# A change to a kernel

A Trainium2 kernel in Tile. Each change is traced through the code before it is run; then its result is given, and at the end why.

## The inputs

From the reference program:

~~~python
D_MODEL = 1024
BATCH = 1
SEQ = 1024
DEPTH = 1
ML_HEADS = 4
ML_HEAD_DIM = 256
ML_W = ML_HEADS * ML_HEAD_DIM
ML_CHUNK = 64
SC_W = D_MODEL
CONV_K = 3
SB_HEADS = 16
SB_HEAD_DIM = 64
SB_W = SB_HEADS * SB_HEAD_DIM
SB_BLOCK = 128
N_BRANCH = 3
D_FF = 4 * D_MODEL
EPS = 1e-6
SPLIT_SIZES = (ML_W, ML_W, ML_W, ML_W, ML_HEADS, ML_HEADS,
               SC_W, SC_W, SC_W,
               SB_W, SB_W, SB_W,
               D_MODEL, D_MODEL, D_MODEL)
N_IN = sum(SPLIT_SIZES)
kernel_name = "hybrid_mlstm_shortconv_stickbreaking_block"
_drawn_inputs = setup_inputs
def setup_inputs(seed: int = 0) -> dict:
    key = jax.random.key(seed)
    ks = jax.random.split(key, 16)
    nrm = jax.random.normal
    x = nrm(ks[0], (BATCH, SEQ, D_MODEL), jnp.float32)
    norm_mix_g = 1.0 + 0.02 * nrm(ks[1], (DEPTH, D_MODEL), jnp.float32)
    w_in = nrm(ks[2], (DEPTH, D_MODEL, N_IN), jnp.float32) * D_MODEL ** -0.5
    b_if = jnp.concatenate([
        0.1 * nrm(ks[3], (DEPTH, ML_HEADS), jnp.float32),
        jnp.linspace(3.0, 6.0, ML_HEADS, dtype=jnp.float32)[None, :]
        + 0.1 * nrm(ks[4], (DEPTH, ML_HEADS), jnp.float32)], axis=-1)
    ml_norm_g = 1.0 + 0.02 * nrm(ks[5], (DEPTH, ML_W), jnp.float32)
    conv_w = nrm(ks[6], (DEPTH, CONV_K, SC_W), jnp.float32) * CONV_K ** -0.5
    w_ml_proj = nrm(ks[7], (DEPTH, ML_W, D_MODEL), jnp.float32) * ML_W ** -0.5
    w_sc_proj = nrm(ks[8], (DEPTH, SC_W, D_MODEL), jnp.float32) * SC_W ** -0.5
    w_sb_proj = nrm(ks[9], (DEPTH, SB_W, D_MODEL), jnp.float32) * SB_W ** -0.5
    w_out = nrm(ks[10], (DEPTH, D_MODEL, D_MODEL), jnp.float32) * D_MODEL ** -0.5
    norm_mlp_g = 1.0 + 0.02 * nrm(ks[11], (DEPTH, D_MODEL), jnp.float32)
    w_up = nrm(ks[12], (DEPTH, D_MODEL, D_FF), jnp.float32) * D_MODEL ** -0.5
    w_down = nrm(ks[13], (DEPTH, D_FF, D_MODEL), jnp.float32) * D_FF ** -0.5
    norm_final_g = 1.0 + 0.02 * nrm(ks[14], (D_MODEL,), jnp.float32)
    return {"x": x, "norm_mix_g": norm_mix_g, "w_in": w_in, "b_if": b_if,
            "ml_norm_g": ml_norm_g, "conv_w": conv_w, "w_ml_proj": w_ml_proj,
            "w_sc_proj": w_sc_proj, "w_sb_proj": w_sb_proj, "w_out": w_out,
            "norm_mlp_g": norm_mlp_g, "w_up": w_up, "w_down": w_down,
            "norm_final_g": norm_final_g}
def setup_inputs(seed=0):
    import zlib
    import numpy as np
    out = dict(_drawn_inputs(seed))
    spreads = {}
    factors = {'ml_norm_g': 6.076, 'norm_mlp_g': 3.568, 'norm_final_g': 2.872}
    for name, (base, spread) in spreads.items():
        noise = np.random.default_rng([zlib.crc32(name.encode()), seed]).standard_normal(out[name].shape)
        drawn = base * np.exp(spread * noise) if base else spread * noise
        out[name] = __import__('jax').numpy.asarray(drawn.astype(out[name].dtype))
    for name, factor in factors.items():
        out[name] = (out[name] * factor).astype(out[name].dtype)
    return out
~~~

## The kernel

This version passes the check below. Parts that the changes do not touch are left out, as marked.

~~~python
from collections import deque
from contextlib import ExitStack
import concourse.bass as bass
import concourse.tile as tile
from concourse import mybir
from concourse.masks import make_identity
from concourse._compat import with_exitstack
F32 = mybir.dt.float32
F32R = mybir.dt.float32r
AF = mybir.ActivationFunctionType
ALU = mybir.AluOpType
PSUM = bass.MemoryType.PSUM
DRAM = bass.MemoryType.DRAM
P = 128
S = 1024
D = 1024
KO = D // P
FF = 4096
EPS = 1e-6
GW = 516
WW = 1056
WP = WW // 2
C_Q, C_K, C_V, C_O = 0, 1024, 2048, 3072
C_SCB, C_SCC, C_SCU = 4104, 5128, 6152
C_SBQ, C_SBK, C_SBV = 7176, 8200, 9224
C_GML, C_GSC, C_GSB = 10248, 11272, 12296
N_R, N_F = 64, 23
N_RAW, N_HI, N_LO, N_SM = 2, 5, 5, 160
GROUPS = ((0, 1), (2, 3), (4, 5, 6, 7))
AHEAD = 2000
NSC = 8
# ... lines 32 to 50 left out
):
    nc = tc.nc
    x, out = x[0], out[0]
    w_in, w_out, w_up, w_down = w_in[0], w_out[0], w_up[0], w_down[0]
    w_ml_proj, w_sc_proj, w_sb_proj = w_ml_proj[0], w_sc_proj[0], w_sb_proj[0]
    cp = ctx.enter_context(tc.tile_pool(name="cp", bufs=1))
    pp = ctx.enter_context(tc.tile_pool(name="pp", bufs=1, space=PSUM))
    dr = ctx.enter_context(tc.tile_pool(name="dr", bufs=1, space=DRAM))
    owner = {}
    class Ring:
        def __init__(self, tiles, tag):
            self.tag, self.tiles = tag, list(tiles)
            self.free = deque(tiles)
            for t in tiles:
                owner[id(t)] = self
        def get(self):
            assert self.free, self.tag
            return self.free.popleft()
        def carve(self, tag, n):
            return Ring([self.get() for _ in range(n)], tag)
        def absorb(self, *rings):
            for r in rings:
                for t in r.tiles:
                    owner[id(t)] = self
                self.free.extend(r.free)
    def free(*ts):
        for t in ts:
            owner[id(t)].free.append(t)
    def ring(pool, tag, n, shape, dt):
        return Ring([pool.tile(shape, dt, tag=f"{tag}{i}", name=f"{tag}{i}") for i in range(n)], tag)
    ring_r = ring(cp, "gr", N_R, [P, GW], F32R)
    ring_f = ring(cp, "gf", N_F, [P, GW], F32)
    ring_wr = ring(cp, "wr", N_RAW, [P, WW], F32)
# ... lines 84 to 87 left out
    def g(name):
        return rings[name].get()
    def plan(base, **counts):
        for n, c in counts.items():
            rings[n] = base.carve(n, c)
    def unplan(base, *names):
        base.absorb(*[rings.pop(n) for n in names])
    smalls = cp.tile([P, N_SM], F32, tag="smalls", name="smalls")
    small_at = [0]
    def small(n=1):
        o = small_at[0] if small_at[0] + n <= N_SM else 0
        small_at[0] = o + n
        return smalls[:, o:o + n]
    def f32(ap):
        return ap.bitcast(F32)
    mm = nc.tensor.matmul
    def mm3(ps, lh, ll, rh, rl, start, stop, chain=False):
        mm(ps, lh, rh, start=start, stop=False, skip_group_check=chain)
        mm(ps, lh, rl, start=False, stop=False, skip_group_check=chain)
        mm(ps, ll, rh, start=False, stop=stop, skip_group_check=chain)
    def split(hi, lo, src, scale=None):
        if scale is None:
            nc.scalar.activation(hi, src, AF.Copy)
            nc.vector.tensor_tensor(lo, src, f32(hi), ALU.subtract)
        else:
            nc.scalar.activation(hi, src, AF.Copy, scale=scale)
            nc.vector.scalar_tensor_tensor(lo, src, scale, f32(hi), ALU.mult, ALU.subtract)
    def load_split(src, k, parts):
        raw = ring_wr.get()
        n = k * src.shape[-1]
        dst = raw[:, :n]
        nc.sync.dma_start(dst if k == 1 else dst.rearrange("p (k c) -> p k c", k=k), src)
        w = n // len(parts)
        for i, (hi, lo) in enumerate(parts):
            split(hi[:, :w], lo[:, :w], raw[:, i * w:(i + 1) * w])
        free(raw)
    def load_w(w, k0, k, c0, n, kp):
        parts = [(ring_wh.get(), ring_wl.get()) for _ in range(k // kp)]
        load_split(w[k0 * P:(k0 + k) * P, c0:c0 + n].rearrange("(k p) c -> p k c", p=P), k, parts)
        return parts
    def dense_ws(w, c0, rhs, evac):
        parts = load_w(w, 0, KO, c0, P, 4)
# ... lines 130 to 138 left out
        for p in parts:
            free(*p)
    def dense_as(c0, n, evac, order=range(8), parts=None):
        parts = parts or load_w(w_in, 0, 4, c0, n, 2) + load_w(w_in, 4, 4, c0, n, 2)
        for tt in order:
# ... lines 144 to 155 left out
    ident = cp.tile([P, P], F32, tag="ident", name="ident")
    make_identity(nc, ident)
    gmix = cp.tile([P, KO], F32, tag="gmix", name="gmix")
    gml = cp.tile([P, KO], F32, tag="gml", name="gml")
    cw = cp.tile([P, 3, KO], F32, tag="cw", name="cw")
    bif = cp.tile([P, 8], F32, tag="bif", name="bif")
    mhalf = cp.tile([P, 4], F32, tag="mhalf", name="mhalf")
    one_c = cp.tile([P, 1], F32, tag="one_c", name="one_c")
    nc.vector.memset(mhalf, -0.5)
    nc.vector.memset(one_c, 1.0)
    def rstd_of(dst, ssq, n, w=1):
        ms = small(4)
        nc.vector.tensor_scalar(ms[:, :w], ssq, 1.0 / n, EPS, ALU.mult, ALU.add)
        nc.gpsimd.tensor_tensor(dst, ms[:, :w], mhalf[:, :w], ALU.pow)
    plan(banks, tp=2)
    hT = [[None, None] for _ in range(KO)]
    xs = [None] * 8
    def load_x(tt):
        xs[tt] = [ring_f.get(), ring_f.get()]
        for c in range(2):
            eng = nc.scalar if c and tt == 0 else nc.sync
            eng.dma_start(xs[tt][c][:, :512], x[tt * P:(tt + 1) * P, c * 512:(c + 1) * 512])
# ... lines 178 to 191 left out
        for tt in grp:
# ... lines 193 to 220 left out
        for tt in grp:
            free(*xs[tt])
    yml_d = [dr.tile([P, S], F32, tag=f"yml{i}", name=f"yml{i}") for i in range(8)]
    ysc_d = [dr.tile([P, S], F32, tag=f"ysc{i}", name=f"ysc{i}") for i in range(8)]
    ysb_d = [dr.tile([P, S], F32, tag=f"ysb{i}", name=f"ysb{i}") for i in range(8)]
    mb_d = [dr.tile([4, 512], F32, tag=f"mb{i}", name=f"mb{i}") for i in range(2)]
    dec_d = dr.tile([4, 4], F32, tag="decd", name="decd")
    colq = cp.tile([P, 8, 4, 4], F32, tag="colq", name="colq")
    decb = cp.tile([P, 4, 4], F32, tag="decb", name="decb")
    gcol = cp.tile([P, 8, 8], F32, tag="gcol", name="gcol")
# ... lines 231 to 278 left out
        def ev_o(tt, ps):
            if tt % 2 == 0:
                st["e"][tt // 2] = g("e")
            e = st["e"][tt // 2][:, (tt % 2) * 256:(tt % 2 + 1) * 256]
            if h == 3:
                nc.vector.tensor_tensor(gcol[:, tt, :], ps[:, 256:264], bif, ALU.add)
            nc.vector.tensor_scalar(e, ps[:, 0:256], -1.0, 87.0, ALU.mult, ALU.min)
            nc.scalar.activation(e, e, AF.Exp)
# ... lines 287 to 289 left out
        def ev_q(j):
            def f(th, ps):
                hi, lo = g("q"), g("q")
                split(hi[:, :512], lo[:, :512], ps)
                st["q"][j][th] = (hi, lo)
            return f
        def ev_k(j):
            def f(th, ps):
                k = g("k32")
                hi, lo = g("k"), g("k")
                nc.scalar.activation(k[:, :512], ps, AF.Copy, scale=0.0625)
                split(hi[:, :512], lo[:, :512], k[:, :512])
                st["k"][j][th] = (hi, lo)
                st["k32"][j][th] = k
            return f
        def ev_v(tt, ps):
            v = g("v")
            split(v[:, 0:256], v[:, 258:514], ps[:, :256])
            nc.gpsimd.memset(f32(v[:, 256:257]), 1.0)
            nc.gpsimd.memset(f32(v[:, 257:258]), 0.0)
            nc.gpsimd.memset(f32(v[:, 514:516]), 0.0)
            st["v"][tt] = v
# ... lines 312 to 436 left out
    def sb_v(j4):
        vt = [None] * 8
        def ev(tt, ps):
            v = g("V")
            v4 = v[:, 0:512].rearrange("p (a b d) -> p a b d", a=2, b=4)
            p4 = ps[:, 0:256].rearrange("p (a b d) -> p a b d", a=2, b=2)
            split(v4[:, :, 0::3, :], v4[:, :, 1:3, :], p4)
            vt[tt] = v
        dense_as(C_SBV + j4 * 256, 256, ev, range(7, -1, -1))
        return vt
    def sb_qk(p):
        Q = [[None, None], [None, None]]
        T = [[None, None] for _ in range(4)]
        def ev_q(th, ps):
            a, b = g("Q"), g("Q")
            A, B = slice(0, 64), slice(64, 128)
            r = slice(0, 512)
            nc.scalar.activation(a[A, r], ps[A, :], AF.Copy)
            nc.scalar.activation(b[B, r], ps[B, :], AF.Copy)
            nc.vector.tensor_tensor(a[B, r], ps[A, :], f32(a[A, r]), ALU.subtract)
            nc.vector.tensor_tensor(b[A, r], ps[B, :], f32(b[B, r]), ALU.subtract)
            Q[0][th], Q[1][th] = a, b
        def ev_k(th, ps):
            t1, t2, t3, t4 = [g("T") for i in range(4)]
            A, B = slice(0, 64), slice(64, 128)
# ... lines 462 to 557 left out
    BANK = (0, 2, 0, 1, 0, 1, 0)
    FIRST = (True, True, False, True, False, False, False)
    ORDER = (0, 3, 2, 1, 4, 5, 6)
    def move(src, dst, n=None):
        ts = [src.free.popleft() for _ in range(len(src.free) if n is None else n)]
        for t in ts:
            owner[id(t)] = dst
        dst.tiles.extend(ts)
        dst.free.extend(ts)
        return ts
    def pool_tt(dst, a, b, op):
        nc.gpsimd.tensor_tensor(dst[:, :512], a[:, :512], b[:, :512], op)
    def left(get, a11, a12, a21, a22):
        s1, s2, s3, s4 = [get() for _ in range(4)]
        pool_tt(s1, a21, a22, ALU.add)
        pool_tt(s2, s1, a11, ALU.subtract)
        pool_tt(s3, a11, a21, ALU.subtract)
        pool_tt(s4, a12, s2, ALU.subtract)
        return (a11, a12, s2, s1, s3, s4, a22), (s1, s2, s3, s4)
    def right(get, b11, b12, b21, b22):
        t1, t2, t3, t4 = [get() for _ in range(4)]
        pool_tt(t1, b12, b11, ALU.subtract)
        pool_tt(t2, b22, t1, ALU.subtract)
        pool_tt(t3, b22, b12, ALU.subtract)
        pool_tt(t4, b21, t2, ALU.subtract)
        return (b11, b21, t2, t1, t3, b22, t4), (t1, t2, t3, t4)
    def blocks_load(w, c0, get):
        a = [[None, None], [None, None]]
        for k in range(2):
            for n in range(2):
                q = get()
                a[n][k] = q
                nc.sync.dma_start(q[:, :512].rearrange("p (k c) -> p k c", k=4),
                                  w[k * 512:(k + 1) * 512, c0 + n * P:c0 + (n + 1) * P]
                                  .rearrange("(k p) c -> p k c", p=P))
        return a
    def w_part(wts, src):
        wh, wl = wts.get(), wts.get()
        split(wh[:, :512], wl[:, :512], src[:, :512])
        return wh, wl
    t_d = [[dr.tile([P, 512], F32, tag=f"td{i}_{k}", name=f"td{i}_{k}") for k in range(4)] for i in range(4)]
    def sums_h(k, ring):
        b11, b12, b21, b22 = [ring.get() for _ in range(4)]
        for t, (hi, lo) in zip((b11, b12, b21, b22), (hT[k][0], hT[k][1], hT[4 + k][0], hT[4 + k][1])):
            pool_tt(t, f32(hi), f32(lo), ALU.add)
        for i, (d, p, q) in enumerate(((b11, b12, b11), (b12, b22, b12), (b22, b22, b11), (b21, b21, b22))):
            pool_tt(d, p, q, ALU.subtract)
            nc.sync.dma_start(t_d[i][k], d[:, :512])
        free(b11, b12, b21, b22)
    def sc_unit(ct):
        cs, zs = [None, None], [None, None]
        def ev_c(th, ps):
            cs[th] = g("sc")
            nc.scalar.activation(cs[th][:, :512], ps, AF.Copy)
        def ev_u(th, ps):
            z = g("sc")
            zs[th] = z
            if th == 0:
                nc.gpsimd.memset(z[:, 0:2], 0.0)
            else:
                nc.gpsimd.tensor_copy(z[:, 0:2], zs[0][:, 512:514])
            nc.vector.tensor_tensor(z[:, 2:514], cs[th][:, :512], ps, ALU.mult)
            t = cs[th]
            nc.vector.tensor_scalar(t[:, :512], z[:, 2:514], cw[:, 2, ct:ct + 1], None, ALU.mult)
            nc.vector.scalar_tensor_tensor(t[:, :512], z[:, 1:513], cw[:, 1, ct:ct + 1], t[:, :512], ALU.mult, ALU.add)
            nc.vector.scalar_tensor_tensor(t[:, :512], z[:, 0:512], cw[:, 0, ct:ct + 1], t[:, :512], ALU.mult, ALU.add)
            if th == 1:
                free(*zs)
        def ev_b(th, ps):
            t = cs[th]
            nc.vector.tensor_tensor(t[:, :512], t[:, :512], ps, ALU.mult)
            nc.sync.dma_start(ysc_d[ct][:, th * 512:(th + 1) * 512], t[:, :512])
            free(t)
        return [(C_SCC + ct * P, ev_c), (C_SCU + ct * P, ev_u), (C_SCB + ct * P, ev_b)]
    def free_all(a):
        for r in a:
            for hl in r:
                free(*hl)
    merged = [[None, None] for _ in range(KO)]
    mhl = [[None, None] for _ in range(KO)]
    sg_d = [[[dr.tile([P, 512], F32, tag=f"sg{b}_{i}_{t}", name=f"sg{b}_{i}_{t}") for t in range(2)] for i in range(KO)]
            for b in range(3)]
    plan(banks, acc=2, z=2, av=2)
    plan(ring_r, q=8, k=8, v=8, ph=4, ks=2, C=2)
    plan(ring_f, e=4, k32=4, nmb=2, C32=1, ft=8, sc=4)
    for h in (3, 0, 1, 2):
        st = ml_proj(h)
        with tc.high_priority(offset=AHEAD):
            ml_attn(h, st)
        sums_h(h, rings["sc"])
    unplan(ring_r, "q", "k", "v", "ph", "ks", "C")
    unplan(ring_f, "e", "k32", "nmb", "C32", "ft")
    plan(ring_r, Q=6, T=10, V=8, ah=8)
    plan(ring_f, u=6, be=10, yo=2, avt=1)
    conv = [u for ct in range(NSC) for u in sc_unit(ct)]
    vt = None
    for p in range(8):
        if p % 2 == 0:
            vt = sb_v(p // 2)
        Q, T = sb_qk(p)
        with tc.high_priority(offset=AHEAD):
            sb_attn(p, Q, T, vt)
        if p % 2 == 1:
            free(*vt[::-1])
        for c0, ev in conv[len(conv) * p // 8:len(conv) * (p + 1) // 8]:
            dense_ws(w_in, c0, hT, ev)
    for ct in range(2):
        def ev_g(th, ps):
            t = g("sc")
            nc.scalar.activation(t[:, :512], ps, AF.Sigmoid)
            nc.sync.dma_start(sg_d[0][ct][th], t[:, :512])
            free(t)
        dense_ws(w_in, C_GML + ct * P, hT, ev_g)
    unplan(ring_r, "Q", "T", "V", "ah")
    unplan(ring_f, "u", "be", "yo", "avt", "sc")
    unplan(banks, "z", "av", "acc", "tp")
    plan(banks, p=8)
    hB = [None] * 7
    hB[0], hB[1], hB[5] = [hT[k][0] for k in range(4)], [hT[4 + k][0] for k in range(4)], [hT[4 + k][1] for k in range(4)]
    for i, d in ((3, 0), (2, 2), (4, 1), (6, 3)):
        hB[i] = []
        for k in range(4):
            hi, lo = ring_r.get(), ring_r.get()
            nc.sync.dma_start(f32(lo[:, :512]), t_d[d][k])
            nc.scalar.activation(hi[:, :512], f32(lo[:, :512]), AF.Copy)
            nc.vector.tensor_tensor(lo[:, :512], f32(lo[:, :512]), f32(hi[:, :512]), ALU.subtract)
            hB[i].append((hi, lo))
    quarters = Ring([t[:, o:o + 512] for t in ring_wr.tiles for o in (0, 528)], "q")
    own_q = move(ring_f, quarters, 4)
    wts = Ring(ring_wh.tiles + ring_wl.tiles, "wts")
    for k in range(4):
        free(*hT[k][1])
    own_w = move(ring_r, wts)
    def unit(c0, off=0, last=None):
        a = blocks_load(w_in, c0, quarters.get)
        parts, made = left(ring_f.get, a[0][0], a[0][1], a[1][0], a[1][1])
        bank = [None] * 3
        s = {}
        o = slice(off, off + 512)
        for i in ORDER:
            wh, wl = w_part(wts, parts[i])
            if FIRST[i]:
                bank[BANK[i]] = g("p")
            ps = bank[BANK[i]]
            for k in range(4):
                ks = slice(k * P, (k + 1) * P)
                rh, rl = hB[i][k]
                mm3(ps, wh[:, ks], wl[:, ks], rh[:, :512], rl[:, :512], FIRST[i] and k == 0, k == 3, True)
            free(wh, wl)
            if i in (0, 2, 3):
                s[i] = ring_f.get()
                nc.scalar.activation(s[i][:, o], ps, AF.Copy)
            elif i == 6:
                s[6] = ring_f.get()
                nc.scalar.activation(s[6][:, o], ps, last or AF.Copy)
                free(ps)
            else:
                j = {1: 0, 4: 3, 5: 2}[i]
                nc.vector.tensor_tensor(s[j][:, o], s[j][:, o], ps, ALU.add)
                if i != 4:
                    free(ps)
        free(*made, *[q for r in a for q in r])
        return [[s[0], s[2]], [s[6], s[3]]]
    def conv_units(ct):
        cs = unit(C_SCC + ct * P, 2)
        us = unit(C_SCU + ct * P)
        for n in range(2):
            for th in range(2):
                z, t = cs[n][th], us[n][th][:, :512]
                if th == 0:
                    nc.gpsimd.memset(z[:, 0:2], 0.0)
                else:
                    nc.gpsimd.tensor_copy(z[:, 0:2], cs[n][0][:, 512:514])
                nc.vector.tensor_tensor(z[:, 2:514], z[:, 2:514], t, ALU.mult)
                nc.vector.tensor_scalar(t, z[:, 2:514], cw[:, 2, ct + n:ct + n + 1], None, ALU.mult)
                nc.vector.scalar_tensor_tensor(t, z[:, 1:513], cw[:, 1, ct + n:ct + n + 1], t, ALU.mult, ALU.add)
                nc.vector.scalar_tensor_tensor(t, z[:, 0:512], cw[:, 0, ct + n:ct + n + 1], t, ALU.mult, ALU.add)
            free(*cs[n])
        bs = unit(C_SCB + ct * P)
        for n in range(2):
            for th in range(2):
                t = bs[n][th][:, :512]
                nc.gpsimd.tensor_tensor(t, t, us[n][th][:, :512], ALU.mult)
                nc.sync.dma_start(ysc_d[ct + n][:, th * 512:(th + 1) * 512], t)
            free(*us[n], *bs[n])
    for ct in range(NSC, KO, 2):
        conv_units(ct)
    for b, c0 in enumerate((C_GML, C_GSC, C_GSB)):
        for ct in range(2 if b == 0 else 0, KO, 2):
            sg = unit(c0 + ct * P, 0, AF.Sigmoid)
            for n, th in ((0, 0), (1, 1), (0, 1), (1, 0)):
                v = sg[n][th][:, :512]
                if (n, th) != (1, 0):
                    nc.scalar.activation(v, v, AF.Sigmoid)
                nc.sync.dma_start(sg_d[b][ct + n][th], v)
            free(*sg[0], *sg[1])
    for i in ORDER:
        for hl in hB[i]:
            free(*hl)
    for t in own_w:
        wts.free.remove(t)
        owner[id(t)] = ring_r
        ring_r.free.append(t)
    for t in own_q:
        quarters.free.remove(t)
        owner[id(t)] = ring_f
        ring_f.free.append(t)
    ring_wh = Ring(ring_wh.tiles, "wh")
    ring_wl = Ring(ring_wl.tiles, "wl")
    unplan(banks, "p")
    plan(banks, acc=6, tp=2)
    def branch(b, w, yd):
        y = []
        for ko in range(KO):
            y.append([(ring_r.get(), ring_r.get()) for _ in range(2)])
            for th in range(2):
                hi, lo = y[ko][th]
                nc.sync.dma_start(f32(lo[:, :512]), yd[ko][:, th * 512:(th + 1) * 512])
                nc.scalar.activation(hi[:, :512], f32(lo[:, :512]), AF.Copy)
                nc.vector.tensor_tensor(lo[:, :512], f32(lo[:, :512]), f32(hi[:, :512]), ALU.subtract)
        for ct in range(KO):
            sg = [ring_f.get() for _ in range(2)]
            for th in range(2):
                nc.sync.dma_start(sg[th][:, :512], sg_d[b][ct][th])
            def ev_p(th, ps):
                s = sg[th][:, :512]
                nc.vector.tensor_tensor(s, s, ps, ALU.mult)
                if b == 0:
                    merged[ct][th] = sg[th]
                    return
                m = merged[ct][th][:, :512]
                nc.vector.tensor_tensor(m, m, s, ALU.add)
                free(sg[th])
            dense_ws(w, ct * P, y, ev_p)
        free_all(y)
    branch(0, w_ml_proj, yml_d)
    branch(1, w_sc_proj, ysc_d)
    branch(2, w_sb_proj, ysb_d)
    def load_rows(w, r0):
        res = [(g("wd"), g("wd")) for _ in range(2)]
        load_split(w[r0:r0 + P, :], 1, res)
        return res
    x1_d = [[dr.tile([P, 512], F32, tag=f"x1{i}_{c}", name=f"x1{i}_{c}") for c in range(2)] for i in range(8)]
    WHOLE = (0, 1, 6)
    gd = [[[dr.tile([P, 2, 2, 256], F32, tag=f"gd{j}_{i}_{h}", name=f"gd{j}_{i}_{h}") for h in range(1 if i in WHOLE else 2)]
           for i in range(7)] for j in range(FF // 512)]
    gmlp = cp.tile([P, KO], F32, tag="gmlp", name="gmlp")
    ssq = gcol[:, :, 0:2]
    rs2 = gcol[:, :, 4]
    nc.sync.dma_start(gmlp, norm_mlp_g[0].rearrange("(k p) -> p k", p=P))
    plan(ring_r, mh=32, wd=32)
    wo = []
    for ko in range(KO):
        for th in range(2):
            hi, lo = g("mh"), g("mh")
            m = merged[ko][th]
            split(hi[:, :512], lo[:, :512], m[:, :512])
            free(m)
            mhl[ko][th] = (hi, lo)
        if ko > 0:
            wo.append(load_rows(w_out, (ko - 1) * P))
    wo.append(load_rows(w_out, D - P))
    quarters = Ring([t[:, o:o + 512] for t in ring_wr.tiles for o in (0, 528)], "q")
    wts = Ring(ring_wh.tiles + ring_wl.tiles, "wts")
    def operand(ring, srcs):
        hl = [(ring.get(), ring.get()) for _ in srcs]
        for (hi, lo), src in zip(hl, srcs):
            split(hi[:, :512], lo[:, :512], src[:, :512])
        return hl
    h2 = [[None] * KO for _ in range(2)]
    hB = [None] * 7
    t1 = [None] * 4
    def sums23(o, eng):
        for k in range(4):
            eng.tensor_tensor(t1[k][:, o], h2[1][4 + k][:, o], t1[k][:, o], ALU.subtract)
        for k in range(4):
            eng.tensor_tensor(h2[1][k][:, o], h2[1][4 + k][:, o], h2[1][k][:, o], ALU.subtract)
    for c in range(2):
        for tt in range(8):
            th, tl = divmod(tt, 4)
            sl = slice(tl * P, (tl + 1) * P)
            if tl == 0:
                for k in range(4):
                    h2[th][c * 4 + k] = ring_f.get()
            xt = ring_f.get()
            nc.sync.dma_start(xt[:, :512], x[tt * P:(tt + 1) * P, c * 512:(c + 1) * 512])
            ps = g("acc")
            for ko in range(KO):
                lh, ll = mhl[ko][th]
                rh, rl = wo[ko][c]
                mm3(ps, lh[:, sl], ll[:, sl], rh[:, :512], rl[:, :512], ko == 0, ko == KO - 1)
            nc.vector.tensor_tensor(xt[:, :512], xt[:, :512], ps, ALU.add)
            nc.scalar.dma_start(x1_d[tt][c], xt[:, :512])
            pt = g("tp")
            for k in range(4):
                nc.tensor.transpose(pt[:, k * P:(k + 1) * P], xt[:, k * P:(k + 1) * P], ident)
            for k in range(4):
                nc.scalar.activation(h2[th][c * 4 + k][:, sl], pt[:, k * P:(k + 1) * P], AF.Copy,
                                     scale=gmlp[:, c * 4 + k:c * 4 + k + 1])
            free(pt)
            nc.scalar.activation(ps, xt[:, :512], AF.Square, accum_out=ssq[:, tt, c:c + 1])
            free(ps, xt)
            if c == 1 and tt == 3:
                for ko in range(KO):
                    free(*mhl[ko][0])
                hB[1] = operand(rings["mh"], h2[0][4:])
            if c == 1 and tt in (5, 6):
                sums23(slice(0, 256) if tt == 5 else slice(256, 384), nc.gpsimd)
            if c == 1 and tl == 0 and th == 0:
                ua = blocks_load(w_up, 0, quarters.get)
                ul = left(ring_f.get, ua[0][0], ua[0][1], ua[1][0], ua[1][1])
                first = [w_part(wts, ul[0][i]) for i in range(5)]
                free(*ua[0], ua[1][0], *ul[1][:3])
        if c == 0:
# ... lines 872 to 874 left out
            for k in range(4):
                t1[k] = ring_f.get()
                pool_tt(t1[k], h2[1][k], h2[0][k], ALU.subtract)
                free(h2[0][k])
            hB[3] = operand(rings["wd"], t1)
    for ko in range(KO):
        free(*wo[ko][1], *mhl[ko][1])
    unplan(ring_r, "mh", "wd")
    def up_operand(i):
        if i == 2:
            sums23(slice(384, 512), nc.vector)
            hB[2] = operand(ring_r, t1)
        elif i == 4:
            hB[4] = operand(ring_r, h2[1][:4])
            free(*h2[1][:4])
        elif i == 5:
            hB[5] = operand(ring_r, h2[1][4:])
            free(*h2[1][4:])
        elif i == 6:
            t4 = h2[0][4:]
            for k in range(4):
                pool_tt(t4[k], t4[k], t1[k], ALU.subtract)
            free(*t1)
            hB[6] = operand(ring_r, t4)
            free(*t4)
    unplan(banks, "acc", "tp")
    plan(banks, p=8)
    def up_tail(u, s):
        parts, made = left(ring_f.get, s[0], s[6], s[2], s[3])
        for i in (0, 1, 6, 3, 2, 4, 5):
            d = [t[:, :, u % 2, :] for t in gd[u // 2][i]]
            v = parts[i][:, :512]
            if i in WHOLE:
                nc.sync.dma_start(d[0], v.rearrange("p (a c) -> p a c", a=2))
                continue
            hi, lo = gts.get(), gts.get()
            split(hi[:, :512], lo[:, :512], v)
            for dd, t in zip(d, (hi, lo)):
                nc.sync.dma_start(dd, f32(t[:, :512]).rearrange("p (a c) -> p a c", a=2))
            free(hi, lo)
        free(*made, *s.values())
    NU = FF // 256
    for u in range(NU):
        if u == 0:
            a, (parts, made) = ua, ul
        else:
            a = blocks_load(w_up, 2 * u * P, quarters.get)
            parts, made = left(ring_f.get, a[0][0], a[0][1], a[1][0], a[1][1])
        bank = [None] * 3
        s = {}
        for i in (0, 3, 1, 2, 4, 5, 6) if u == 0 else ORDER:
            wh, wl = first[i] if u == 0 and i < 5 else w_part(wts, parts[i])
            if hB[i] is None:
                up_operand(i)
            if FIRST[i]:
                bank[BANK[i]] = g("p")
            ps = bank[BANK[i]]
            for k in range(4):
                ks = slice(k * P, (k + 1) * P)
                rh, rl = hB[i][k]
                mm3(ps, wh[:, ks], wl[:, ks], rh[:, :512], rl[:, :512], FIRST[i] and k == 0, k == 3, True)
            free(wh, wl)
            if i in (0, 2, 3):
                s[i] = ring_f.get()
                nc.scalar.activation(s[i][:, :512], ps, AF.Copy)
            elif i == 6:
                s[6] = ring_f.get()
                nc.scalar.activation(s[6][:, :512], ps, AF.Relu)
                free(ps)
            else:
                j = {1: 0, 4: 3, 5: 2}[i]
                nc.vector.tensor_tensor(s[j][:, :512], s[j][:, :512], ps, ALU.add)
                if i != 4:
                    free(ps)
            if i in (1, 4, 5, 6):
                v = s[{1: 0, 4: 3, 5: 2, 6: 6}[i]][:, :512]
                if i != 6:
                    nc.scalar.activation(v, v, AF.Relu)
                nc.scalar.activation(v, v, AF.Square)
        if u == 0:
            free(made[3], a[1][1])
            own_q = move(ring_f, quarters, 6)
            gts = Ring([], "gts")
            move(ring_r, gts, 6)
            move(ring_r, wts)
        else:
            free(*made, *[q for r in a for q in r])
        if u == NU // 2:
            for tt in range(8):
                ss = small()
                nc.vector.tensor_tensor(ss, ssq[:, tt, 0:1], ssq[:, tt, 1:2], ALU.add)
                rs = small()
                rstd_of(rs, ss, D)
                nc.vector.tensor_tensor(rs2[:, tt:tt + 1], rs, rs, ALU.mult)
        if u < NU - 1:
            up_tail(u, s)
    for t in own_q:
        quarters.tiles.remove(t)
        quarters.free.remove(t)
        owner[id(t)] = ring_f
        ring_f.free.append(t)
    for i in ORDER:
        for hl in hB[i]:
            free(*hl)
    move(ring_r, wts)
    x1 = {}
    def finish(tt):
        sq = small(2)
        for c in range(2):
            scr = ring_f.get()
            nc.scalar.activation(scr[:, :512], x1[tt, c][:, :512], AF.Square, accum_out=sq[:, c:c + 1])
            free(scr)
        ss = small()
        nc.vector.tensor_tensor(ss, sq[:, 0:1], sq[:, 1:2], ALU.add)
        rs = small()
        rstd_of(rs, ss, D)
        for c in range(2):
            v = x1[tt, c][:, :512]
            if c == 0 or tt in (6, 7):
                nc.vector.scalar_tensor_tensor(v, v, rs, gf[c][:, :512], ALU.mult, ALU.mult)
            else:
                nc.scalar.activation(v, v, AF.Copy, scale=rs)
                nc.gpsimd.tensor_tensor(v, v, gf[c][:, :512], ALU.mult)
            (nc.scalar if tt == 7 and c else nc.sync).dma_start(out[tt * P:(tt + 1) * P, c * 512:(c + 1) * 512], v)
    NJ = FF // 512
    def down_raw(j, k):
        if j == 0 and k == 1:
            b = [[ring_f.get(), ring_f.get()] for _ in range(2)]
            for r in range(2):
                f0 = (j * 4 + k * 2 + r) * P
                for c in range(2):
                    nc.sync.dma_start(b[r][c][:, :512], w_down[f0:f0 + P, c * 512:(c + 1) * 512])
            return b, [t for r in b for t in r]
        raw = [ring_wr.get(), ring_wr.get()]
        for r in range(2):
            f0 = (j * 4 + k * 2 + r) * P
            nc.sync.dma_start(raw[r][:, :1024], w_down[f0:f0 + P, :])
        return [[raw[r][:, c * 512:(c + 1) * 512] for c in range(2)] for r in range(2)], raw
    def down_left(j, tp, i):
        hi, lo = wts.get(), wts.get()
        src = [t[:, tp].rearrange("p k c -> p (k c)") for t in gd[j][i]]
        if i in WHOLE:
            nc.sync.dma_start(f32(lo[:, :512]), src[0])
            nc.scalar.activation(hi[:, :512], f32(lo[:, :512]), AF.Copy)
            nc.vector.tensor_tensor(lo[:, :512], f32(lo[:, :512]), f32(hi[:, :512]), ALU.subtract)
        else:
            nc.sync.dma_start(f32(hi[:, :512]), src[0])
            nc.sync.dma_start(f32(lo[:, :512]), src[1])
        return hi, lo
    for j in range(NJ):
        wB = [[None, None] for _ in range(7)]
        gl = [None] * 7
        if j == 0:
            blocks, held = [], []
            for k in range(2):
                b, raw = down_raw(j, k)
                parts, made = right(ring_f.get, b[0][0], b[0][1], b[1][0], b[1][1])
                blocks.append(parts)
                held += [*raw, *made]
            for i in ORDER:
                gl[i] = down_left(j, 0, i)
                for k in range(2):
                    wB[i][k] = w_part(wts, blocks[k][i])
            free(*held)
        else:
            for k in range(2):
                b, raw = down_raw(j, k)
                parts, made = right(ring_f.get, b[0][0], b[0][1], b[1][0], b[1][1])
                for i in range(7):
                    wB[i][k] = w_part(wts, parts[i])
                free(*raw, *made)
        if j == NJ - 1:
            gf = [ring_f.get() for _ in range(2)]
            for c in range(2):
                nc.sync.dma_start(gf[c][:, :512], norm_final_g.unsqueeze(0)[:, c * 512:(c + 1) * 512].broadcast_to([P, 512]))
        for tp in range(2):
            if j or tp:
                for i in ORDER:
                    gl[i] = down_left(j, tp, i)
            bank = [[None] * 3 for _ in range(2)]
            for i in ORDER:
                for t in range(2):
                    if FIRST[i]:
                        bank[t][BANK[i]] = g("p")
                    ps = bank[t][BANK[i]]
                    for k in range(2):
                        o = slice(k * 256 + t * P, k * 256 + (t + 1) * P)
                        rh, rl = wB[i][k]
                        mm3(ps, gl[i][0][:, o], gl[i][1][:, o], rh[:, :512], rl[:, :512], FIRST[i] and k == 0, k == 1, True)
                    tl = tp * 2 + t
                    tt, c = ((tl, 0), (tl, 0), (tl, 1), (4 + tl, 1), (4 + tl, 1), (tl, 1), (4 + tl, 0))[i]
                    r2 = rs2[:, tt:tt + 1]
                    if (tt, c) not in x1:
                        x1[tt, c] = ring_f.get()
                        nc.scalar.activation(x1[tt, c][:, :512], ps, AF.Copy, scale=r2)
                    elif i in (0, 3):
                        sn = ring_f.get()
                        acc = x1[tt, c][:, :512]
                        nc.scalar.activation(sn[:, :512], ps, AF.Copy, scale=r2)
                        nc.gpsimd.tensor_tensor(acc, acc, sn[:, :512], ALU.add)
                        free(sn)
                    else:
                        acc = x1[tt, c][:, :512]
                        nc.vector.scalar_tensor_tensor(acc, ps, r2, acc, ALU.mult, ALU.add)
                    if i in (1, 5, 6):
                        free(ps)
                    if 1 <= j <= 4 and i == 2 * (j - 1) % 7:
                        xr = ring_f.get()
                        v = (tl + 4 * (j // 3), j % 2)
                        nc.sync.dma_start(xr[:, :512], x1_d[v[0]][v[1]])
                        acc = x1[v][:, :512]
                        nc.gpsimd.tensor_tensor(acc, acc, xr[:, :512], ALU.add)
                        free(xr)
                    if j == NJ - 1 and i in (5, 6):
                        finish(tl if i == 5 else 4 + tl)
                free(*gl[i])
            if j == 0 and tp == 0:
                up_tail(NU - 1, s)
                move(gts, wts)
        for i in ORDER:
            free(*wB[i][0], *wB[i][1])
_INS = ["x", "norm_mix_g", "w_in", "b_if", "ml_norm_g", "conv_w", "w_ml_proj", "w_sc_proj",
        "w_sb_proj", "w_out", "norm_mlp_g", "w_up", "w_down", "norm_final_g"]
_OUTS = [((1, 1024, 1024), "float32")]
def kernel(**inputs):
    import numpy as _np
    import concourse.bacc as _bacc
    import concourse.tile as _tile
    from concourse import mybir as _mybir
    from concourse.bass_utils import run_bass_kernel_spmd as _run
    nc = _bacc.Bacc("TRN2", target_bir_lowering=False, num_devices=1)
    arrays, args = {}, []
    for name in _INS:
        a = _np.ascontiguousarray(inputs[name])
        arrays[f"in_{name}_dram"] = a
        args.append(nc.dram_tensor(f"in_{name}_dram", a.shape, _mybir.dt.from_np(a.dtype), kind="ExternalInput").ap())
    for i, (shape, dtype) in enumerate(_OUTS):
        dt = _mybir.dt.from_np(_np.dtype(dtype))
        args.append(nc.dram_tensor(f"out_{i}_dram", shape, dt, kind="ExternalOutput").ap())
    with _tile.TileContext(nc, schedule_with_timeline_sim=True) as tc:
        hybrid_block_kernel(tc, *args)
    r = _run(nc, [arrays], core_ids=[0])
    got = tuple(r.results[0][f"out_{i}_dram"] for i in range(len(_OUTS)))
    return got[0]
~~~

## The check

Each version is built for the chip and then run in the instruction-level simulator with its race detector on. The run must end, and the outputs must be finite and agree with the reference within bounds. A version can fail by a data race, a semaphore race, a deadlock, NaN or inf, wrong values, a read of memory that it has not written, or a refusal by the build. The simulator fills memory that was never written with NaN and refuses most reads of bytes that still belong to an earlier tile. Tile gives a tile its slot at its first write; tiles of one tag take their slots in the order in which the code first writes them, while other ready work may be reordered; a deadlock over slots is found when the kernel is built. The race detector takes semaphore waits and drains, with what follows from them, as order. Queue order serves between TensorE's matmuls and transposes, except in the row-tile case below; on another engine it does not order a compute instruction's write after an earlier compute instruction's read, whatever the distance. It also counts as data races, when nothing orders them, two engines on one PSUM bank and 32-partition quadrant, reads included; two matmuls from different row tiles of one tiling mode into one bank and quadrant; and two Pool instructions in which different Q7 cores both read or both write the same 16 partitions, the cores being counted from each operand's start partition. A wait on an engine's compute instruction covers its earlier compute instructions. Most reads of SBUF or PSUM bytes last written under another tensor's name are refused, padding included.

## Change 1, to the kernel above

~~~diff
--- before.py
+++ after.py
@@ -629,6 +629,19 @@
             nc.sync.dma_start(ysc_d[ct][:, th * 512:(th + 1) * 512], t[:, :512])
             free(t)
         return [(C_SCC + ct * P, ev_c), (C_SCU + ct * P, ev_u), (C_SCB + ct * P, ev_b)]
+    NJ = FF // 512
+    wt_d = [[[dr.tile([P, 512], F32, tag=f"wt{i}_{j}_{k}", name=f"wt{i}_{j}_{k}") for k in range(2)] for j in range(NJ)]
+            for i in range(4)]
+    def sums_down(j, k):
+        b11, b12, b21, b22 = [ring_f.get() for _ in range(4)]
+        for r, row in enumerate(((b11, b12), (b21, b22))):
+            f0 = (j * 4 + k * 2 + r) * P
+            for c in range(2):
+                nc.sync.dma_start(row[c][:, :512], w_down[f0:f0 + P, c * 512:(c + 1) * 512])
+        for i, (d, p, q) in enumerate(((b11, b12, b11), (b12, b22, b12), (b22, b22, b11), (b21, b21, b22))):
+            pool_tt(d, p, q, ALU.subtract)
+            nc.sync.dma_start(wt_d[i][j][k], d[:, :512])
+        free(b11, b12, b21, b22)
     def free_all(a):
         for r in a:
             for hl in r:
@@ -742,6 +755,7 @@
             free(*us[n], *bs[n])
     for ct in range(NSC, KO, 2):
         conv_units(ct)
+    todo = [(j, k) for j in range(NJ) for k in range(2)]
     for b, c0 in enumerate((C_GML, C_GSC, C_GSB)):
         for ct in range(2 if b == 0 else 0, KO, 2):
             sg = unit(c0 + ct * P, 0, AF.Sigmoid)
@@ -751,6 +765,9 @@
                     nc.scalar.activation(v, v, AF.Sigmoid)
                 nc.sync.dma_start(sg_d[b][ct + n][th], v)
             free(*sg[0], *sg[1])
+            for _ in range(2 if len(todo) > 8 else 1):
+                if todo:
+                    sums_down(*todo.pop(0))
     for i in ORDER:
         for hl in hB[i]:
             free(*hl)
@@ -798,9 +815,7 @@
         load_split(w[r0:r0 + P, :], 1, res)
         return res
     x1_d = [[dr.tile([P, 512], F32, tag=f"x1{i}_{c}", name=f"x1{i}_{c}") for c in range(2)] for i in range(8)]
-    WHOLE = (0, 1, 6)
-    gd = [[[dr.tile([P, 2, 2, 256], F32, tag=f"gd{j}_{i}_{h}", name=f"gd{j}_{i}_{h}") for h in range(1 if i in WHOLE else 2)]
-           for i in range(7)] for j in range(FF // 512)]
+    gd = [[dr.tile([P, 2, 2, 256], F32, tag=f"gd{j}_{i}", name=f"gd{j}_{i}") for i in range(7)] for j in range(NJ)]
     gmlp = cp.tile([P, KO], F32, tag="gmlp", name="gmlp")
     ssq = gcol[:, :, 0:2]
     rs2 = gcol[:, :, 4]
@@ -902,16 +917,7 @@
     def up_tail(u, s):
         parts, made = left(ring_f.get, s[0], s[6], s[2], s[3])
         for i in (0, 1, 6, 3, 2, 4, 5):
-            d = [t[:, :, u % 2, :] for t in gd[u // 2][i]]
-            v = parts[i][:, :512]
-            if i in WHOLE:
-                nc.sync.dma_start(d[0], v.rearrange("p (a c) -> p a c", a=2))
-                continue
-            hi, lo = gts.get(), gts.get()
-            split(hi[:, :512], lo[:, :512], v)
-            for dd, t in zip(d, (hi, lo)):
-                nc.sync.dma_start(dd, f32(t[:, :512]).rearrange("p (a c) -> p a c", a=2))
-            free(hi, lo)
+            nc.sync.dma_start(gd[u // 2][i][:, :, u % 2, :], parts[i][:, :512].rearrange("p (a c) -> p a c", a=2))
         free(*made, *s.values())
     NU = FF // 256
     for u in range(NU):
@@ -954,8 +960,6 @@
         if u == 0:
             free(made[3], a[1][1])
             own_q = move(ring_f, quarters, 6)
-            gts = Ring([], "gts")
-            move(ring_r, gts, 6)
             move(ring_r, wts)
         else:
             free(*made, *[q for r in a for q in r])
@@ -966,10 +970,8 @@
                 rs = small()
                 rstd_of(rs, ss, D)
                 nc.vector.tensor_tensor(rs2[:, tt:tt + 1], rs, rs, ALU.mult)
-        if u < NU - 1:
-            up_tail(u, s)
-    for t in own_q:
-        quarters.tiles.remove(t)
+        up_tail(u, s)
+    for t in own_q[:4]:
         quarters.free.remove(t)
         owner[id(t)] = ring_f
         ring_f.free.append(t)
@@ -996,103 +998,77 @@
                 nc.scalar.activation(v, v, AF.Copy, scale=rs)
                 nc.gpsimd.tensor_tensor(v, v, gf[c][:, :512], ALU.mult)
             (nc.scalar if tt == 7 and c else nc.sync).dma_start(out[tt * P:(tt + 1) * P, c * 512:(c + 1) * 512], v)
-    NJ = FF // 512
-    def down_raw(j, k):
-        if j == 0 and k == 1:
-            b = [[ring_f.get(), ring_f.get()] for _ in range(2)]
-            for r in range(2):
-                f0 = (j * 4 + k * 2 + r) * P
-                for c in range(2):
-                    nc.sync.dma_start(b[r][c][:, :512], w_down[f0:f0 + P, c * 512:(c + 1) * 512])
-            return b, [t for r in b for t in r]
-        raw = [ring_wr.get(), ring_wr.get()]
-        for r in range(2):
-            f0 = (j * 4 + k * 2 + r) * P
-            nc.sync.dma_start(raw[r][:, :1024], w_down[f0:f0 + P, :])
-        return [[raw[r][:, c * 512:(c + 1) * 512] for c in range(2)] for r in range(2)], raw
+    def down_right(j, k, i):
+        q = quarters.get()
+        if i in (0, 1, 5):
+            f0 = (j * 4 + k * 2 + (i > 0)) * P
+            c = 512 if i == 5 else 0
+            nc.sync.dma_start(q[:, :512], w_down[f0:f0 + P, c:c + 512])
+        else:
+            nc.sync.dma_start(q[:, :512], wt_d[{3: 0, 4: 1, 2: 2, 6: 3}[i]][j][k])
+        hl = w_part(wts, q)
+        free(q)
+        return hl
     def down_left(j, tp, i):
         hi, lo = wts.get(), wts.get()
-        src = [t[:, tp].rearrange("p k c -> p (k c)") for t in gd[j][i]]
-        if i in WHOLE:
-            nc.sync.dma_start(f32(lo[:, :512]), src[0])
-            nc.scalar.activation(hi[:, :512], f32(lo[:, :512]), AF.Copy)
-            nc.vector.tensor_tensor(lo[:, :512], f32(lo[:, :512]), f32(hi[:, :512]), ALU.subtract)
-        else:
-            nc.sync.dma_start(f32(hi[:, :512]), src[0])
-            nc.sync.dma_start(f32(lo[:, :512]), src[1])
+        nc.sync.dma_start(f32(lo[:, :512]), gd[j][i][:, tp].rearrange("p k c -> p (k c)"))
+        nc.scalar.activation(hi[:, :512], f32(lo[:, :512]), AF.Copy)
+        nc.vector.tensor_tensor(lo[:, :512], f32(lo[:, :512]), f32(hi[:, :512]), ALU.subtract)
         return hi, lo
-    for j in range(NJ):
-        wB = [[None, None] for _ in range(7)]
-        gl = [None] * 7
-        if j == 0:
-            blocks, held = [], []
-            for k in range(2):
-                b, raw = down_raw(j, k)
-                parts, made = right(ring_f.get, b[0][0], b[0][1], b[1][0], b[1][1])
-                blocks.append(parts)
-                held += [*raw, *made]
-            for i in ORDER:
-                gl[i] = down_left(j, 0, i)
-                for k in range(2):
-                    wB[i][k] = w_part(wts, blocks[k][i])
-            free(*held)
-        else:
-            for k in range(2):
-                b, raw = down_raw(j, k)
-                parts, made = right(ring_f.get, b[0][0], b[0][1], b[1][0], b[1][1])
-                for i in range(7):
-                    wB[i][k] = w_part(wts, parts[i])
-                free(*raw, *made)
-        if j == NJ - 1:
-            gf = [ring_f.get() for _ in range(2)]
-            for c in range(2):
-                nc.sync.dma_start(gf[c][:, :512], norm_final_g.unsqueeze(0)[:, c * 512:(c + 1) * 512].broadcast_to([P, 512]))
-        for tp in range(2):
-            if j or tp:
-                for i in ORDER:
-                    gl[i] = down_left(j, tp, i)
-            bank = [[None] * 3 for _ in range(2)]
-            for i in ORDER:
-                for t in range(2):
-                    if FIRST[i]:
-                        bank[t][BANK[i]] = g("p")
-                    ps = bank[t][BANK[i]]
-                    for k in range(2):
-                        o = slice(k * 256 + t * P, k * 256 + (t + 1) * P)
-                        rh, rl = wB[i][k]
-                        mm3(ps, gl[i][0][:, o], gl[i][1][:, o], rh[:, :512], rl[:, :512], FIRST[i] and k == 0, k == 1, True)
-                    tl = tp * 2 + t
-                    tt, c = ((tl, 0), (tl, 0), (tl, 1), (4 + tl, 1), (4 + tl, 1), (tl, 1), (4 + tl, 0))[i]
-                    r2 = rs2[:, tt:tt + 1]
+    def down_step(ps, i, j, t, gl, wB):
+        tp, tt = divmod(t, 2)
+        for k in range(2):
+            o = slice(k * 256 + tt * P, k * 256 + (tt + 1) * P)
+            mm3(ps, gl[tp][0][:, o], gl[tp][1][:, o], wB[k][0][:, :512], wB[k][1][:, :512],
+                i in (0, 1, 3) and j == 0 and k == 0, j == NJ - 1 and k == 1, True)
+    def down_take(ps, i, t):
+        tt, c = ((t, 0), (t, 0), (t, 1), (4 + t, 1), (4 + t, 1), (t, 1), (4 + t, 0))[i]
+        acc = x1[tt, c][:, :512]
+        nc.vector.scalar_tensor_tensor(acc, ps, rs2[:, tt:tt + 1], acc, ALU.mult, ALU.add)
+        if i in (1, 5, 6):
+            free(ps)
+        if i in (5, 6):
+            ready.append(tt)
+    gf = [ring_f.get() for _ in range(2)]
+    for c in range(2):
+        nc.sync.dma_start(gf[c][:, :512], norm_final_g.unsqueeze(0)[:, c * 512:(c + 1) * 512].broadcast_to([P, 512]))
+    ready = []
+    bank0 = bank1 = None
+    for i in (0, 1, 2, 3, 5, 4, 6):
+        if i in (0, 1, 3):
+            new = [g("p") for _ in range(4)]
+            if i == 0:
+                bank0 = new
+            else:
+                bank1 = new
+        bank = bank1 if i in (1, 3, 5) else bank0
+        ops = []
+        for j in range(NJ):
+            wB = [down_right(j, k, i) for k in range(2)]
+            gl = [down_left(j, tp, i) for tp in range(2)]
+            if j == 2:
+                for t in range(4):
+                    tt, c = ((t, 0), (t, 0), (t, 1), (4 + t, 1), (4 + t, 1), (t, 1), (4 + t, 0))[i]
                     if (tt, c) not in x1:
                         x1[tt, c] = ring_f.get()
-                        nc.scalar.activation(x1[tt, c][:, :512], ps, AF.Copy, scale=r2)
-                    elif i in (0, 3):
-                        sn = ring_f.get()
-                        acc = x1[tt, c][:, :512]
-                        nc.scalar.activation(sn[:, :512], ps, AF.Copy, scale=r2)
-                        nc.gpsimd.tensor_tensor(acc, acc, sn[:, :512], ALU.add)
-                        free(sn)
-                    else:
-                        acc = x1[tt, c][:, :512]
-                        nc.vector.scalar_tensor_tensor(acc, ps, r2, acc, ALU.mult, ALU.add)
-                    if i in (1, 5, 6):
-                        free(ps)
-                    if 1 <= j <= 4 and i == 2 * (j - 1) % 7:
-                        xr = ring_f.get()
-                        v = (tl + 4 * (j // 3), j % 2)
-                        nc.sync.dma_start(xr[:, :512], x1_d[v[0]][v[1]])
-                        acc = x1[v][:, :512]
-                        nc.gpsimd.tensor_tensor(acc, acc, xr[:, :512], ALU.add)
-                        free(xr)
-                    if j == NJ - 1 and i in (5, 6):
-                        finish(tl if i == 5 else 4 + tl)
-                free(*gl[i])
-            if j == 0 and tp == 0:
-                up_tail(NU - 1, s)
-                move(gts, wts)
-        for i in ORDER:
-            free(*wB[i][0], *wB[i][1])
+                        nc.sync.dma_start(x1[tt, c][:, :512], x1_d[tt][c])
+            if i < 6:
+                for t in range(4):
+                    down_step(bank[t], i, j, t, gl, wB)
+                free(*[a for hl in wB + gl for a in hl])
+            else:
+                ops.append((wB, gl))
+        for t in range(4):
+            if i == 6:
+                for j in range(NJ):
+                    wB, gl = ops[j]
+                    down_step(bank[t], i, j, t, gl, wB)
+            down_take(bank[t], i, t)
+            if i == 6:
+                finish(ready.pop())
+        if i == 5:
+            while ready:
+                finish(ready.pop(0))
 _INS = ["x", "norm_mix_g", "w_in", "b_if", "ml_norm_g", "conv_w", "w_ml_proj", "w_sc_proj",
         "w_sb_proj", "w_out", "norm_mlp_g", "w_up", "w_down", "norm_final_g"]
 _OUTS = [((1, 1024, 1024), "float32")]
~~~

### Trace

1. Hunks, in order.
 - Hunk 1 adds `NJ`, 64 DRAM tiles `wt_d[i][j][k]` and `sums_down(j, k)`. That function takes four `ring_f` tiles, loads `w_down`, makes four Pool differences, each followed by a store.
 - Hunk 2 adds the list `todo` of (j, k).
 - Hunk 3 pops `todo` inside the gate loop.
 - Hunk 4 makes `gd` one tile per (j, i) and drops `WHOLE`.
 - Hunk 5 makes `up_tail` store every part unsplit.
 - Hunk 6 drops `gts`.
 - Hunk 7 runs `up_tail` for every u and returns only `own_q[:4]` to `ring_f`.
 - Hunk 8 replaces the down loop. Product i is now outermost, j is inside it, PSUM holds the sums over j, `x1` is preloaded from `x1_d`, and the right operands come from `w_down` or `wt_d`.

2. `sums_down` values. The tuples give b11 = b12-b11 (t1, index 0), b12 = b22-b12 (t3, index 1), b22 = b22-t1 (t2, index 2) and b21 = b21-t2 (t4, index 3). `right` returned `(b11, b21, t2, t1, t3, b22, t4)`, so i=3 is t1, i=4 is t3, i=2 is t2 and i=6 is t4. The map `{3: 0, 4: 1, 2: 2, 6: 3}` agrees. The second difference reads the old b12 and the original b22, since b22 is overwritten only by the third. The algebra closes.

3. `sums_down` operands. All are F32 SBUF tiles on Pool, with `:512` inside GW = 516. No PSUM operand appears. In `ring_f`, 23 tiles less the 4 in `own_q` leave 19. `unit` has freed `made`, and `free(*sg[0], *sg[1])` comes before the call, so four are available.

4. Does the gate loop drain `todo`? `todo` starts with NJ * 2 = 8 * 2 = 16 entries. For b=0, `range(2, 8, 2)` gives ct = 2, 4, 6, which is 3 trips. For b=1 and b=2, `range(0, 8, 2)` gives 4 trips each. The total is 11.
 - The count `2 if len(todo) > 8 else 1` is evaluated once per trip.
 - Trip 1: 16 to 14. Trip 2: 14 to 12. Trip 3: 12 to 10. Trip 4 (b=1, ct=0): 10 > 8, so 10 to 8.
 - Trip 5: 8 > 8 is false, so 8 to 7. Trips 6 to 11: 6, 5, 4, 3, 2, 1.
 - After trip 11 one entry is left. Pops go from the front, so it is the last one, (7, 1).

5. Is (7, 1) handled elsewhere? The names `todo` and `sums_down` occur in no later hunk. The loop `for ct in range(NSC, KO, 2)` calls only `conv_units` and is empty, since NSC = 8 = KO. The omitted lines inside unchanged functions predate `wt_d`. So `wt_d[0..3][7][1]` receive no write: the only writer is `nc.sync.dma_start(wt_d[i][j][k], d[:, :512])`.

6. Are those tiles read? `down_right(j, k, i)` runs for j in `range(NJ)` and k in `range(2)`. For i=0 and i=1 it reads `w_down` directly. For i=2, the third product, j=7, k=1 issues `nc.sync.dma_start(q[:, :512], wt_d[2][7][1])`. The source is a DRAM tile with no earlier write. The same happens at i=3 (index 0), i=4 (index 1) and i=6 (index 3). No condition skips j=7. This is a read of memory the kernel never wrote, on every schedule. If let through, NaN would go into `split` and the matmuls.

7. `gd` layout. `up_tail` writes `[:, :, u % 2, :]`, shape [P, 2, 256], from 512 columns viewed as a=2. `down_left` reads `[:, tp]`, shape [P, 2, 256], flattened to 512. Writes from u = 2j and 2j+1 cover both halves. With `up_tail(u, s)` unconditional, u = 15 fills gd[7]. Closed.

8. `wts` capacity. It starts with 5 + 5 tiles. At u=0, 56 of the 64 `ring_r` tiles sit in `hB`, so 8 move over. After the up loop the 56 are freed and moved, giving 74. At i=6 every (wB, gl) is kept: 8 tiles times 8 values of j = 64. That fits.

9. `quarters` and `ring_f`. `quarters` has 4 slices plus 6 tiles; 4 return, leaving 6, and `down_right` holds one at a time. `ring_f` then has 21: 16 of `x1`, 2 of `gf`, and 1 scratch in `finish` make 19.

10. PSUM. `p` has 8 banks. i=0 takes 4 and i=1 takes the other 4, which are freed in `down_take`. i=3 takes those 4 again, and i=5 continues them. `bank0` carries 0, 2, 4, 6, matching `BANK`. The start flag is set only for i in (0, 1, 3) at j=0, k=0, on the first matmul of each bank. Each group has a bank of its own, so one `first_mm` clears no other group's bits. The Trainium skill's PSUM page says a matmul without it adds where the bit is set, and VectorE reads between products do not change the bits. The resumed sums in i=2, 4, 5, 6 are therefore sound.

11. `x1` and `finish`. (t,0) takes i=0 and 1, (t,1) takes 2 and 5, (4+t,1) takes 3 and 4, and (4+t,0) takes 6. The `x1_d` load at j == 2 occurs once per key and before `down_take`. `finish` for 0..3 comes after i=5, and for 4..7 after each i=6 take. `rs2` was written at u = 8. The omitted `dense_ws` and `ml_attn` lines do not bear on any of this.

12. Weighing. Algebra, banks and ring counts hold. The one fault is the drain count: 4 * 2 + 7 * 1 = 15 of 16 units. It is certain, and is first met at i=2, j=7, k=1. The forecast is a refusal as a read of never-written DRAM; NaN downstream would be only the consequence of the same read.

Verdict before the run: it reads memory that it has not written, or goes out of bounds (chance of passing: 3 in 100).

### Result

The version produced NaN or inf.

~~~text
NonfiniteError: wt2_7_1_475 has 65536 nan elements, 100%
~~~

## Trying a fix

Step 4 of the trace already found this fault: the gate loop leaves unit (7, 1) undone. `wt2_7_1` in the message is `wt_d[2][7][1]`, and its 65536 nan elements, 100%, are the whole 128 by 512 tile. A lower threshold must yield 16 pops in 11 trips.

~~~diff
--- before.py
+++ after.py
@@ -766,5 +766,5 @@
                 nc.sync.dma_start(sg_d[b][ct + n][th], v)
             free(*sg[0], *sg[1])
-            for _ in range(2 if len(todo) > 8 else 1):
+            for _ in range(2 if len(todo) > 6 else 1):
                 if todo:
                     sums_down(*todo.pop(0))
~~~

The list now goes 16, 14, 12, 10, 8, 6 in five double trips and reaches 0 in six single ones, so all 64 `wt_d` tiles are written before the down loop reads them. The extra unit finds its four `ring_f` tiles as the others do. The `x1`, PSUM and `wts` counts hold on recount, and so does the product map. What remains is a fault in the rewritten down loop that the NaN hid. Chance of passing: 90 in 100.

The patched version passed the check.

The run confirms the count: with `> 6` the 11 trips drain all 16 units, so every `wt_d` tile is written before the down loop reads it. The patch cures the fault, adds no order beyond the dependencies of the unit it restores, and gives up no part of the change. Its pass also shows that the NaN hid no second failure of this check; the patched version was not run on a chip.

## Why change 1 failed

The rule is in the code: every `wt_d[i][j][k]` read by `down_right` must first be stored by `sums_down(j, k)`, and nothing but the drain in the gate loop calls it. The kernel before the change had no `wt_d`; it computed these sums on chip with `right`.

A chip would be harmed too: products 2, 3, 4 and 6 would use whatever DRAM held there. That follows from the code; not run on a chip.

The trace in hindsight. The cause forecast was right, and so was the first tile read; the form was not quite. Steps 4 to 6 decided it, and the run bears them out.

Step 12 is false in "a refusal as a read of never-written DRAM": the run reported a `NonfiniteError` on the DRAM tile itself, with every element NaN, rather than refusing an unwritten read.

The recounts in steps 8 to 10 hold: 74 `wts` tiles against 64 held, 19 of 21 `ring_f` tiles, 8 banks. The patched version keeps that down loop and differs only in the threshold, so its pass settles those doubts for the simulator. No deciding step rested on left-out lines.

To carry over. When precomputed tiles are produced by draining a work list inside another loop, count that loop's real trips, shortened ranges included, and sum the drains under the printed threshold. Compare the total with every index that the later reader visits.
